# A change to a kernel

A Trainium2 kernel in Tile. Each change is traced through the code before it is run; then its result is given, and at the end why.

## The inputs

From the reference program:

~~~python
D_MODEL = 1024
BATCH = 1
SEQ = 512
DEPTH = 2
SSM_GROUPS = 32
SSM_GROUP_CH = 16
SSM_WIDTH = SSM_GROUPS * SSM_GROUP_CH
SSM_STATE = 64
DT_MIN = 1e-3
DT_MAX = 1e-1
ATTN_HEADS = 4
ATTN_HEAD_DIM = 64
ATTN_V_DIM = 2 * ATTN_HEAD_DIM
QK_WIDTH = ATTN_HEADS * 2 * ATTN_HEAD_DIM
ATTN_WIDTH = ATTN_HEADS * ATTN_V_DIM
Q_BLOCK = 128
NEG_BIG = -1e30
IN_SIZES = (SSM_WIDTH, QK_WIDTH, QK_WIDTH, ATTN_WIDTH, D_MODEL, D_MODEL)
IN_WIDTH = sum(IN_SIZES)
IN_SPLITS = [int(s) for s in np.cumsum(IN_SIZES)[:-1]]
PEER_HEADS = 8
PEER_N_KEYS = 128
PEER_N_EXPERTS = PEER_N_KEYS * PEER_N_KEYS
PEER_KEY_DIM = 256
PEER_HALF = PEER_KEY_DIM // 2
PEER_TOPK = 16
PEER_TOKEN_BLOCK = 128
RMS_EPS = 1e-6
kernel_name = 'hybrid_s5_diffattn_peer_adaln'
~~~

The reference program's inputs, by name, type and shape:

~~~text
x: float32 [1, 512, 1024]
c: float32 [1, 1024]
ada_w: float32 [2, 1024, 6144]
ada_b: float32 [2, 6144]
norm1_w: float32 [2, 1024]
norm2_w: float32 [2, 1024]
w_in: float32 [2, 1024, 4096]
ssm_log_dt: float32 [2, 32]
ssm_a_re: float32 [2, 32, 64]
ssm_a_im: float32 [2, 32, 64]
ssm_b_re: float32 [2, 32, 64, 16]
ssm_b_im: float32 [2, 32, 64, 16]
ssm_c_re: float32 [2, 32, 16, 64]
ssm_c_im: float32 [2, 32, 16, 64]
ssm_d: float32 [2, 32, 16]
ssm_glu_w: float32 [2, 512, 2048]
q_norm_w: float32 [2, 64]
k_norm_w: float32 [2, 64]
lambda_q1: float32 [2, 64]
lambda_k1: float32 [2, 64]
lambda_q2: float32 [2, 64]
lambda_k2: float32 [2, 64]
subln_w: float32 [2, 128]
attn_up_w: float32 [2, 512, 1024]
w_out: float32 [2, 1024, 1024]
peer_wq: float32 [2, 1024, 2048]
peer_k1: float32 [2, 128, 128]
peer_k2: float32 [2, 128, 128]
peer_u: float32 [2, 16384, 1024]
peer_v: float32 [2, 16384, 1024]
~~~

## The kernel

This version passes the check below. Parts that the changes do not touch are left out, as marked.

~~~python
import math
from contextlib import ExitStack, contextmanager
import concourse.bass as bass
import concourse.tile as tile
from concourse import mybir
from concourse._compat import with_exitstack
from concourse.masks import make_identity
F32 = mybir.dt.float32
F32R = mybir.dt.float32r
BF16 = mybir.dt.bfloat16
I32 = mybir.dt.int32
U32 = mybir.dt.uint32
# ... lines 13 to 15 left out
DEPTH = 2
D = 1024
SEQ = 512
NK = 128
NEXP = NK * NK
HEADS = 4
PH = 8
TOPK = 16
EPS = 1e-6
NEG = -3.4028235e38
RND = 12582912.0
TABW = 1024 + 512 + 128
DENSE = (1, 2, 3)
# ... lines 29 to 40 stand in the diff
def run(stream):
    for _ in stream:
        pass
@with_exitstack
def trunk(ctx, tc, x, c, ada_w, ada_b, n1, n2, w_in, log_dt, a_re, a_im, b_re, b_im, c_re, c_im, dsk,
          glu_w, qn, kn, lam, subln, up_w, w_out, wq, pk, u_tab, v_tab, u_t, out):
    nc = tc.nc
    V, S, G, T = nc.vector, nc.scalar, nc.gpsimd, nc.tensor
    ctx.enter_context(nc.allow_non_contiguous_dma(reason="small layout loads"))
    const = ctx.enter_context(tc.tile_pool(name="const", bufs=1))
    dram = ctx.enter_context(tc.tile_pool(name="dram", bufs=1, space=bass.MemoryType.DRAM))
    keep = ctx.enter_context(tc.tile_pool(name="keep", bufs=1))
    wp = ctx.enter_context(tc.tile_pool(name="wp", bufs=4))
    sgp = ctx.enter_context(tc.tile_pool(name="sgp", bufs=3))
    sm = ctx.enter_context(tc.tile_pool(name="sm", bufs=3))
    @contextmanager
    def phase(name, sb, psum):
        with ExitStack() as st:
            yield [st.enter_context(tc.tile_pool(name=name + n, bufs=b)) for n, b in sb] + [
                st.enter_context(tc.tile_pool(name=name + n, bufs=b, space=bass.MemoryType.PSUM)) for n, b in psum]
# ... lines 61 to 66 left out
    ones = const.tile([128, 128], F32, name="ones")
    V.memset(ones, 1.0)
    iota128 = const.tile([128, 128], F32, name="iota128")
    G.iota(iota128, pattern=[[1, 128]], base=0, channel_multiplier=0, allow_small_or_imprecise_dtypes=True)
# ... lines 71 to 73 left out
    G.affine_select(out=causal, in_=causal, pattern=[[-1, 128]], compare_op=ALU.is_ge, fill=-1e30, base=0,
                    channel_multiplier=1)
    xm = [dram.tile([SEQ, D], F32, name=f"xm{l}") for l in range(DEPTH)]
# ... lines 77 to 80 left out
    wd = [dram.tile([8 * NT, 128, 128, 16], F32, name=f"wd{l}") for l in range(DEPTH)]
# ... lines 82 to 84 left out
    csil = const.tile([128, 8], F32, name="csil")
    S.activation(csil, ccol, AF.Tanh, scale=0.5)
    V.tensor_scalar(csil, csil, 0.5, 0.5, op0=ALU.mult, op1=ALU.add)
    V.tensor_tensor(csil, csil, ccol, op=ALU.mult)
    mags, carries, dcols, lams, pks, cols = [], [], [], [], [], []
    def layer_consts(l):
# ... lines 91 to 102 left out
        nc.scalar.dma_start(lt, lam[l:l + 1].to_broadcast([128, 4, 64]))
        V.tensor_tensor(lt[:, 0:2], lt[:, 0:2], lt[:, 2:4], op=ALU.mult)
        l2 = sm.tile([128, 2], F32, name="l2")
        V.reduce_sum(l2, lt[:, 0:2], axis=AX.X)
        S.activation(l2, l2, AF.Exp)
        nl = keep.tile([128, 1], F32, name=f"nlam{l}")
        V.tensor_tensor(nl, l2[:, 1:2], l2[:, 0:1], op=ALU.subtract)
        V.tensor_scalar(nl, nl, linit, None, op0=ALU.subtract)
        lams.append(nl)
# ... lines 112 to 118 stand in the diff
            return sm.tile([128, 16], F32, name=f"t16_{cnt[0]}", bufs=1)
        def tt(o, a, b, op):
            V.tensor_tensor(o, a, b, op=op)
        lr, li, dt = t16(), t16(), t16()
# ... lines 123 to 125 left out
        G.tensor_tensor(dt, ebase, dt, op=ALU.pow)
        mag = keep.tile([128, 16], F32, name=f"mag{l}")
        tt(mag, lr, dt, ALU.mult)
        G.tensor_tensor(mag, ebase, mag, op=ALU.pow)
# ... lines 130 to 136 left out
        V.tensor_scalar(n, n, RND, None, op0=ALU.subtract)
        c1, c2 = 6.28125, 1.9350051879882812e-3
        c3 = 2 * math.pi - c1 - c2
        for cc in (c1, c2, c3):
            V.scalar_tensor_tensor(th, n, -cc, th, op0=ALU.mult, op1=ALU.add)
        hv, z, sn, cs = n, t16(), t16(), t16()
        V.tensor_scalar(hv, th, 0.5, None, op0=ALU.mult)
# ... lines 144 to 150 left out
        V.scalar_tensor_tensor(sn, sn, 1.0, hv, op0=ALU.add, op1=ALU.mult)
        poly(cs, [-1.0 / f(14), 1.0 / f(12), -1.0 / f(10), 1.0 / f(8), -1.0 / f(6), 1.0 / f(4), -1.0 / f(2)])
        ct, st_ = t16(), t16()
        V.scalar_tensor_tensor(st_, cs, 1.0, sn, op0=ALU.add, op1=ALU.mult)
        V.tensor_scalar(st_, st_, 2.0, None, op0=ALU.mult)
# ... lines 156 to 160 left out
        V.tensor_scalar(nr, nr, 1.0, None, op0=ALU.subtract)
# ... lines 162 to 168 left out
        tt(fr, fr, t1, ALU.add)
# ... lines 170 to 172 left out
        tt(fi, fi, t1, ALU.subtract)
        tt(fi, fi, den, ALU.mult)
        def b16(a):
            return a.unsqueeze(2).to_broadcast([128, 16, 16])
        bri = tp.tile([128, 2, 16, 16], F32, name="bri", tag="zq")
# ... lines 178 to 184 stand in the diff
        tt(bb[:, 1], bri[:, 1], b16(fr), ALU.mult)
        tt(t2, bri[:, 0], b16(fi), ALU.mult)
# ... lines 187 to 193 stand in the diff
                    V.tensor_copy(blk[64 * h:64 * h + 64, :, j, 32 * j + 16 * h:32 * j + 16 * h + 16],
                                  bb[64 * h:64 * h + 64, k].rearrange("p (s j) h -> p s j h", j=4)[:, :, j])
            for q in range(4):
                tr = ptr()
                for j in range(4):
                    T.transpose(tr[:, 128 * j:128 * j + 128], blk[:, q, j], ident)
                bo = tp.tile([128, 2, 256], F32, name="bo", tag="wT")
                S.copy(bo, tr.rearrange("p (a n) -> p a n", a=2))
                nc.sync.dma_start(tabd[l][2 * q:2 * q + 2, :, 1024 + 256 * k:1280 + 256 * k].rearrange("a p n -> p a n"),
                                  bo)
                yield
# ... lines 205 to 211 stand in the diff
            V.tensor_copy(ctv[sl, :, :, 0, 16 * h:16 * h + 16], cri[sl, 0].rearrange("p (a s) h -> p a s h", s=2))
            V.tensor_scalar(ctv[sl, :, :, 1, 16 * h:16 * h + 16], cri[sl, 1].rearrange("p (a s) h -> p a s h", s=2),
                            -1.0, None, op0=ALU.mult)
        nc.sync.dma_start(tabd[l][:, :, 1536:].rearrange("a p n -> p a n"),
# ... lines 216 to 223 stand in the diff
            w = 1
            while w < 256:
                lr_ = er[:, :, w - 1:w].to_broadcast([128, 2, w])
                li_ = ei[:, :, w - 1:w].to_broadcast([128, 2, w])
                tt(er[:, :, w:2 * w], er[:, :, 0:w], lr_, ALU.mult)
                tt(tmp[:, :, 0:w], ei[:, :, 0:w], li_, ALU.mult)
                tt(er[:, :, w:2 * w], er[:, :, w:2 * w], tmp[:, :, 0:w], ALU.subtract)
                tt(ei[:, :, w:2 * w], ei[:, :, 0:w], lr_, ALU.mult)
                tt(tmp[:, :, 0:w], er[:, :, 0:w], li_, ALU.mult)
                tt(ei[:, :, w:2 * w], ei[:, :, w:2 * w], tmp[:, :, 0:w], ALU.add)
                w *= 2
            nc.sync.dma_start(tabd[l][a, :, 0:1024], e.rearrange("p c s n -> p (c s n)"))
            yield
    def load_w(src, col, rows):
        res = []
        for k in range(rows // 512):
            t = wp.tile([128, 4, 512], F32, name="wt")
# ... lines 241 to 260 stand in the diff
            if j // 2 in (1, 4):
                b = sgp.tile([128, 512], F32, name="sg")[0:1]
                nc.scalar.dma_start(b, (n1 if j < 6 else n2)[l:l + 1, 512 * (j % 2):512 * (j % 2) + 512])
                V.scalar_tensor_tensor(r, r, 1.0, b, op0=ALU.add, op1=ALU.mult)
            nc.scalar.dma_start(md[l][j // 2:j // 2 + 1, 512 * (j % 2):512 * (j % 2) + 512], r)
            yield
    def row(l, j, t):
        nc.scalar.dma_start(t, md[l][j:j + 1].to_broadcast([128, D]))
        return t
    def rstd_of(ss, n, width):
        r = sm.tile([128, 16], F32, name="rstd")
# ... lines 272 to 278 stand in the diff
        uT = fp.tile([128, 4, SEQ], F32, name="uT")
        yT = fp.tile([128, 4, SEQ], F32, name="yT")
        attT = fp.tile([128, HEADS, SEQ], F32, name="attT")
# ... lines 282 to 288 stand in the diff
            return trp.tile([128, 512], F32, name="tr")
        def but():
            return bup.tile([128, 512], F32, name="bu")
        def sgt():
            return sgp.tile([128, 512], F32, name="sg")
# ... lines 294 to 296 left out
        def tok(i):
            return slice(128 * i, 128 * i + 128)
        def to_T(src, i, put):
            for k in range(0, 8, 4):
                tr = trt()
# ... lines 302 to 304 left out
        def put_mod(o):
            def put(k, i, tr):
                for j in range(4):
# ... lines 308 to 310 left out
                    else:
                        S.activation(hT[:, k + j, tok(i)], tr[:, j], AF.Identity, bias=sh, scale=s1)
            return put
        def put_copy(k, i, tr):
            S.copy(hT[:, k:k + 4, tok(i)], tr)
        def normed(xt, xn):
            ss = sm.tile([128, 1], F32, name="ss")
            S.activation(xn, xt, AF.Square, accum_out=ss)
            r = rstd_of(ss, D, 1)
            V.tensor_scalar(xn, xt, r, None, op0=ALU.mult)
# ... lines 321 to 328 stand in the diff
                yield
        def zmm(w, act, i, nk):
            p = mmt()
            for k in range(nk):
                T.matmul(p, act[:, k, tok(i)], w[k], start=(k == 0), stop=(k == nk - 1))
            return p
        def z_u():
            w = load_w(w_in[l], 0, D)
# ... lines 337 to 342 left out
        def ssm(hf):
            mag, cr = mags[l], carries[l]
            hs = slice(256 * hf, 256 * hf + 256)
            for q in range(4):
                xs, tabs = [], []
                for a in (2 * q, 2 * q + 1):
                    tab = tp.tile([128, 2048], F32, name="tab")
                    nc.sync.dma_start(tab[:, 0:TABW], tabd[l][a])
                    tabs.append(tab)
                    er, ei = tab[:, 0:512], tab[:, 512:1024]
                    bbv = tab[:, 1024:1536].rearrange("p (k s n) -> p k s n", k=2, s=2)
                    bu = []
                    for k in range(2):
                        p = but()
                        for s in range(2):
# ... lines 358 to 365 stand in the diff
                    V.tensor_tensor(wt[:, 1], bu[0], ei, op=ALU.mult)
                    G.tensor_tensor(vt[:, 0], vt[:, 0], wt[:, 0], op=ALU.add)
                    G.tensor_tensor(vt[:, 1], vt[:, 1], wt[:, 1], op=ALU.subtract)
                    for k in range(2):
                        for s in range(2):
                            st = 2 * a + s
                            V.tensor_tensor_scan(yt[:, k, 256 * s:256 * s + 256],
                                                 mag[:, st:st + 1].to_broadcast([128, 256]),
# ... lines 374 to 386 left out
                for b in range(2):
                    ctv = tabs[b][:, 1536:1664].rearrange("p (s k n) -> p s k n", s=2, k=2)
# ... lines 389 to 393 left out
                yy = tp.tile([128, 256], F32, name="yy")
# ... lines 395 to 397 left out
        def qkv():
            for which in (2, 3, 1):
                w = load_w(w_in[l], 512 * which, D)
                for i in range(4):
                    p = zmm(w, hT, i, 8)
                    if which == 3:
                        S.copy(vv[:, i], p)
                        yield
                        continue
                    dst, cidx = ((kT, 1), (qT, 0))[which == 1]
                    zq = tp.tile([128, 512], F32, name="zq")
                    S.activation(zq, p, AF.Square)
                    ss8 = sm.tile([128, 8], F32, name="ss8")
                    V.reduce_sum(ss8, zq.rearrange("p (g n) -> p g n", g=8), axis=AX.X)
                    r = rstd_of(ss8, 64, 8)
                    V.tensor_tensor(zq.rearrange("p (g n) -> p g n", g=8), p.rearrange("p (g n) -> p g n", g=8),
                                    r.unsqueeze(2).to_broadcast([128, 8, 64]), op=ALU.mult)
                    tr = trt()
                    for h in range(HEADS):
                        T.transpose(tr[:, 128 * h:128 * h + 128], zq[:, 128 * h:128 * h + 128], ident)
                    S.mul(dst[:, :, tok(i)], tr.rearrange("p (h n) -> p h n", h=HEADS), cols[l][:, cidx:cidx + 1])
                    yield
        def attention(i):
            nk = 128 * (i + 1)
            ops = atp.tile([128, 512], F32, name="at")
            for h in range(HEADS):
                sc = scp.tile([128, 2, 512], F32, name="sc")
                for k in range(2):
                    T.matmul(sc[:, k, :nk], qT[64 * k:64 * k + 64, h, tok(i)], kT[64 * k:64 * k + 64, h, :nk],
                             start=True, stop=True)
                V.tensor_tensor(sc[:, :, nk - 128:nk], sc[:, :, nk - 128:nk],
                                causal.unsqueeze(1).to_broadcast([128, 2, 128]), op=ALU.add)
                nm = sm.tile([128, 2], F32, name="nm")
                V.tensor_reduce(nm, sc[:, :, :nk], axis=AX.X, op=ALU.max, negate=True)
                pe = tp.tile([128, 2, 512], F32, name="pe", bufs=1)
                sums = sm.tile([128, 2], F32, name="sums")
                for k in range(2):
                    S.activation(pe[:, k, :nk], sc[:, k, :nk], AF.Exp, bias=nm[:, k:k + 1],
                                 accum_out=sums[:, k:k + 1])
                rc = sm.tile([128, 2], F32, name="rc")
                V.reciprocal(rc, sums)
                V.tensor_tensor(rc[:, 1:2], rc[:, 1:2], lams[l], op=ALU.mult)
                S.mul(pe[:, 1, :nk], pe[:, 1, :nk], rc[:, 1:2])
                V.scalar_tensor_tensor(pe[:, 0, :nk], pe[:, 0, :nk], rc[:, 0:1], pe[:, 1, :nk], op0=ALU.mult,
                                       op1=ALU.add)
                tr = trt()
                for b in range(i + 1):
                    T.transpose(tr[:, 128 * b:128 * b + 128], pe[:, 0, 128 * b:128 * b + 128], ident)
                wT = tp.tile([128, 512], F32, name="wT")
                S.copy(wT[:, :nk], tr[:, :nk])
                for b in range(i + 1):
                    T.matmul(ops[:, 128 * h:128 * h + 128], wT[:, 128 * b:128 * b + 128],
                             vv[:, b, 128 * h:128 * h + 128], start=(b == 0), stop=(b == i))
                yield
            oo = tp.tile([128, 512], F32, name="zq")
            S.activation(oo, ops, AF.Square)
            ss4 = sm.tile([128, 4], F32, name="ss4")
            V.reduce_sum(ss4, oo.rearrange("p (g n) -> p g n", g=4), axis=AX.X)
            r = rstd_of(ss4, 128, 4)
            V.tensor_tensor(oo.rearrange("p (g n) -> p g n", g=4), ops.rearrange("p (g n) -> p g n", g=4),
                            r.unsqueeze(2).to_broadcast([128, 4, 128]), op=ALU.mult)
            tr = trt()
            for h in range(HEADS):
                T.transpose(tr[:, 128 * h:128 * h + 128], oo[:, 128 * h:128 * h + 128], ident)
            S.mul(attT[:, :, tok(i)], tr.rearrange("p (h n) -> p h n", h=HEADS), cols[l][:, 2:3])
            yield
        def gate_s(tiles, mg):
            for n in range(2):
                w = load_w(w_in[l], 2048 + 512 * n, D)
                for i in tiles:
# ... lines 468 to 474 stand in the diff
                wv = load_w(glu_w[l], 512 * n, 512)
                wg = load_w(glu_w[l], 1024 + 512 * n, 512)
                for i in tiles:
                    pg = zmm(wg, yT, i, 4)
                    sg = sgt()
                    S.activation(sg, pg, AF.Sigmoid)
# ... lines 481 to 487 stand in the diff
                wu = load_w(up_w[l], 512 * n, 512)
                for i in tiles:
                    pg = zmm(wa, hT, i, 8)
                    sg = sgt()
                    S.activation(sg, pg, AF.Sigmoid)
# ... lines 493 to 514 stand in the diff
                to_T(xn, i, put_mod(2))
                if i in DENSE:
                    nc.sync.dma_start(hd[l][:, DENSE.index(i)], hT[:, :, tok(i)])
                else:
                    s2 = row(l, 4, b4())
                    V.tensor_tensor(xn, xn, s2, op=ALU.mult)
                    sh2 = row(l, 3, b4())
                    G.tensor_tensor(xn, xn, sh2, op=ALU.add)
                    nc.sync.dma_start(h0[l], xn)
                yield
        def top16(src, n, vals, ids):
            tmp = tp.tile([128, 256], F32, name="tk")
            V.max(vals[:, 0:8], src)
            V.match_replace(tmp[:, :n], vals[:, 0:8], src, NEG)
            V.max(vals[:, 8:16], tmp[:, :n])
            V.max_index(ids[:, 0:8], vals[:, 0:8], src)
            V.max_index(ids[:, 8:16], vals[:, 8:16], tmp[:, :n])
        def route(tiles, csv, e12, idx):
            t0, n = 128 * tiles[0], 128 * len(tiles)
# ... lines 534 to 540 stand in the diff
                    for k in range(8):
                        T.matmul(pq, w[k][:, o:o + 128], hT[:, k, t0:t0 + n], start=(k == 0), stop=(k == 7))
                    S.copy(pqT[:, s, :n], pq)
                for j, i in enumerate(tiles):
                    pss = but()
                    for s in range(2):
                        T.matmul(pss[:, 128 * s:128 * s + 128], pqT[:, s, tok(j)], pks[l][:, s], start=True, stop=True)
# ... lines 548 to 562 left out
                    V.tensor_copy(ijf, ij)
                    for s in range(2):
                        oh = tp.tile([128, TOPK, TOPK], F32, name="oh")
                        V.tensor_tensor(oh, ijf[:, s].unsqueeze(2).to_broadcast([128, TOPK, TOPK]),
# ... lines 567 to 572 stand in the diff
                mx = sm.tile([128, PH], F32, name="mx")
                V.tensor_copy(mx.unsqueeze(2), g[:, :, 0:1])
                V.tensor_tensor(g, g, mx.unsqueeze(2).to_broadcast([128, PH, TOPK]), op=ALU.subtract)
                S.activation(g, g, AF.Exp)
                sg8 = sm.tile([128, PH], F32, name="sg8")
                V.reduce_sum(sg8, g, axis=AX.X)
                V.reciprocal(sg8, sg8)
                V.tensor_tensor(g, g, sg8.unsqueeze(2).to_broadcast([128, PH, TOPK]), op=ALU.mult)
                if i in idx:
                    e = e12[i]
# ... lines 583 to 597 stand in the diff
            gh = sm.tile([128, 128], F32, name="gh", bufs=2)
            V.tensor_copy(gh, ghi)
            yield
            io = iota128.unsqueeze(1).to_broadcast([128, 8, 128])
            def wide(a, o):
                return a[:, o:o + 8].unsqueeze(2).to_broadcast([128, 8, 128])
# ... lines 604 to 615 stand in the diff
                if b % 2 == 0:
                    stg = tp.tile([128, 128, 16], F32, name="stg", tag="tab")
                for q in range(2):
                    p = but().rearrange("p (t e) -> p t e", t=4)
                    for j in range(4):
                        jj = 4 * q + j
# ... lines 622 to 628 stand in the diff
        mg = {}
# ... lines 630 to 662 stand in the diff
            hx = wp.tile([128, 2, D], F32, name="wt")[:, 0].rearrange("p (k n) -> p k n", k=8)
            nc.sync.dma_start(hx, hd[l][:, d])
# ... lines 665 to 746 stand in the diff
        g2 = row(l, 5, gp.tile([128, D], F32, name="gt"))
        V.tensor_tensor(acc, acc, g2, op=ALU.mult)
# ... lines 749 to 778 stand in the diff
_INS = ['x', 'c', 'ada_w', 'ada_b', 'n1', 'n2', 'w_in', 'log_dt', 'a_re', 'a_im', 'b_re', 'b_im', 'c_re', 'c_im',
        'dsk', 'glu_w', 'qn', 'kn', 'lam', 'subln', 'up_w', 'w_out', 'wq', 'pk', 'u_tab', 'v_tab', 'u_t']
_OUTS = [((SEQ, D), 'float32')]
# ... lines 782 to 805 left out
def kernel(**inputs):
# ... lines 807 to 814 left out
    for name in _INS:
        a = _np.ascontiguousarray(laid[name])
        arrays[f"in_{name}_dram"] = a
        args.append(nc.dram_tensor(f"in_{name}_dram", a.shape, _mybir.dt.from_np(a.dtype), kind="ExternalInput").ap())
    for i, (shape, dtype) in enumerate(_OUTS):
        dt = _mybir.dt.from_np(_np.dtype(dtype))
        args.append(nc.dram_tensor(f"out_{i}_dram", shape, dt, kind="ExternalOutput").ap())
# ... lines 822 to 825 left out
~~~

## The check

Each version is built for the chip and then run in the instruction-level simulator with its race detector on. The run must end, and the outputs must be finite and agree with the reference within bounds. A version can fail by a data race, a semaphore race, a deadlock, NaN or inf, wrong values, a read of memory that it has not written, or a refusal by the build. The simulator fills memory that was never written with NaN and refuses most reads of bytes that still belong to an earlier tile. Tile gives a tile its slot at its first write; tiles of one tag take their slots in the order in which the code first writes them, while other ready work may be reordered; a deadlock over slots is found when the kernel is built.

## Change 1, to the kernel above

~~~diff
--- before.py
+++ after.py
@@ -29,12 +29,14 @@
 NT = len(DENSE)
 ND = 128 * NT
 def interleave(*streams):
+    run(interleaved(*streams))
+def interleaved(*streams):
     live = [[iter(s), n, 0] for s, n in streams]
     while live:
         live.sort(key=lambda e: e[2] / e[1])
         e = live[0]
         try:
-            next(e[0])
+            yield next(e[0])
             e[2] += 1
         except StopIteration:
             live.remove(e)
@@ -112,7 +114,7 @@
         k2 = keep.tile([128, 2, 128], F32, name=f"pk{l}")
         nc.scalar.dma_start(k2, pk[l])
         pks.append(k2)
-    def ssm_tables(l, tp, ptr):
+    def ssm_tables(l, tp, bp, ptr):
         cnt = [0]
         def t16():
             cnt[0] += 1
@@ -178,7 +180,7 @@
         nc.scalar.dma_start(bri[:, 0], b_re[l])
         nc.scalar.dma_start(bri[:, 1], b_im[l])
         bb = tp.tile([128, 2, 16, 16], F32, name="bb", tag="pe", bufs=1)
-        t2 = tp.tile([128, 16, 16], F32, name="t2", tag="sw", bufs=1)
+        t2 = tp.tile([128, 16, 16], F32, name="t2", tag="sw")
         tt(bb[:, 0], bri[:, 0], b16(fr), ALU.mult)
         tt(t2, bri[:, 1], b16(fi), ALU.mult)
         tt(bb[:, 0], bb[:, 0], t2, ALU.subtract)
@@ -187,7 +189,7 @@
         tt(bb[:, 1], bb[:, 1], t2, ALU.add)
         yield
         for k in range(2):
-            blk = tp.tile([128, 4, 4, 128], F32, name="blk", tag="tab")
+            blk = bp.tile([128, 4, 4, 128], F32, name="blk", tag="attT")
             G.memset(blk, 0.0)
             for h in range(2):
                 for j in range(4):
@@ -205,7 +207,7 @@
         cri = tp.tile([128, 2, 16, 16], F32, name="cri", tag="zq")
         nc.scalar.dma_start(cri[:, 0], c_re[l])
         nc.scalar.dma_start(cri[:, 1], c_im[l])
-        ctv = tp.tile([128, 8, 2, 2, 32], F32, name="ctv", tag="sy", bufs=1)
+        ctv = bp.tile([128, 8, 2, 2, 32], F32, name="ctv", tag="attT")
         G.memset(ctv, 0.0)
         for h in range(2):
             sl = slice(64 * h, 64 * h + 64)
@@ -216,8 +218,8 @@
                           ctv.rearrange("p a s k n -> p a (s k n)"))
         yield
         for a in range(8):
-            e = tp.tile([128, 2, 2, 256], F32, name="e", tag="sv", bufs=2 if l == 0 else 1)
-            tmp = tp.tile([128, 2, 128], F32, name="etmp", tag="sw", bufs=1)
+            e = tp.tile([128, 2, 2, 256], F32, name="e", tag="sv")
+            tmp = tp.tile([128, 2, 128], F32, name="etmp", tag="sw")
             er, ei = e[:, 0], e[:, 1]
             V.tensor_copy(er[:, :, 0:1], ct[:, 2 * a:2 * a + 2].unsqueeze(2))
             V.tensor_copy(ei[:, :, 0:1], st_[:, 2 * a:2 * a + 2].unsqueeze(2))
@@ -241,20 +243,25 @@
             nc.sync.dma_start(t, src[512 * k:512 * k + 512, col:col + 512].rearrange("(k p) n -> p k n", p=128))
             res += [t[:, j] for j in range(4)]
         return res
-    def mods(l, chunks, pool, psum, tag, kk=4):
+    def mods(l, chunks, pool, psum, tag, kk=4, cact=None):
         for j in chunks:
-            r = sgp.tile([128, 512], F32, name="sg")
+            r = sgp.tile([128, 512], F32, name="sg") if cact is None else None
             for k in range(8):
                 if k % kk == 0:
                     w = pool.tile([128, kk, 512], F32, name="wt" if kk == 4 else "aw")
                     nc.sync.dma_start(w, ada_w[l, 128 * k:128 * (k + kk), 512 * j:512 * j + 512].rearrange(
                         "(k p) n -> p k n", p=128))
-                if k == 0:
+                if cact is not None:
+                    if k == 0:
+                        p = psum.tile([128, 512], F32, name=tag)
+                    T.matmul(p, cact[:, k], w[:, k % kk], start=(k == 0), stop=(k == 7))
+                elif k == 0:
                     V.tensor_scalar(r, w[:, 0], csil[:, 0:1], None, op0=ALU.mult)
                 else:
                     V.scalar_tensor_tensor(r, w[:, k % kk], csil[:, k:k + 1], r, op0=ALU.mult, op1=ALU.add)
-            p = psum.tile([128, 512], F32, name=tag)
-            T.matmul(p, ones, r, start=True, stop=True)
+            if cact is None:
+                p = psum.tile([128, 512], F32, name=tag)
+                T.matmul(p, ones, r, start=True, stop=True)
             r = sgp.tile([128, 512], F32, name="sg")[0:1]
             nc.scalar.dma_start(r, ada_b[l:l + 1, 512 * j:512 * j + 512])
             V.tensor_tensor(r, p[0:1], r, op=ALU.add)
@@ -272,7 +279,7 @@
         V.tensor_scalar(r[:, :width], ss, 1.0 / n, EPS, op0=ALU.mult, op1=ALU.add)
         G.tensor_tensor(r[:, :width], r[:, :width], nhalf[:, :width], op=ALU.pow)
         return r[:, :width]
-    def front(l, xsrc, fp, tp, mmp, bup, trp, scp, atp, spec):
+    def front(l, xsrc, xtiles, fp, tp, mmp, bup, trp, scp, atp, spec):
         kT = fp.tile([128, HEADS, SEQ], F32, name="kT")
         vv = fp.tile([128, 4, 512], F32, name="vv")
         qT = fp.tile([128, HEADS, SEQ], F32, name="qT")
@@ -282,7 +289,7 @@
         hT = fp.tile([128, 8, SEQ], F32, name="hT")
         mcol = sm.tile([128, 4, 8], F32, name="mcol", bufs=1)
         def b4():
-            return tp.tile([128, D], F32, name="b4", bufs=6)
+            return tp.tile([128, D], F32, name="b4", bufs=5)
         def mmt():
             return mmp.tile([128, 512], F32, name="mm")
         def trt():
@@ -321,8 +328,11 @@
         def norm1():
             load_cols(0, 0)
             for i in range(4):
-                xt = b4()
-                nc.sync.dma_start(xt, xsrc[tok(i)])
+                if i in xtiles:
+                    xt = xtiles[i]
+                else:
+                    xt = b4()
+                    nc.sync.dma_start(xt, xsrc[tok(i)])
                 xn = b4()
                 normed(xt, xn)
                 to_T(xn, i, put_mod(0))
@@ -358,8 +368,8 @@
                             T.matmul(p[:, 256 * s:256 * s + 256], bbv[:, k, s], uT[:, q, hs], start=True, stop=True)
                         bu.append(p)
                     vt = tp.tile([128, 2, 512], F32, name="sv")
-                    wt = tp.tile([128, 2, 512], F32, name="sw", bufs=1)
-                    yt = tp.tile([128, 2, 512], F32, name="sy", bufs=1)
+                    wt = tp.tile([128, 2, 512], F32, name="sw")
+                    yt = tp.tile([128, 2, 512], F32, name="sy")
                     V.tensor_tensor(vt[:, 0], bu[0], er, op=ALU.mult)
                     V.tensor_tensor(wt[:, 0], bu[1], ei, op=ALU.mult)
                     V.tensor_tensor(vt[:, 1], bu[1], er, op=ALU.mult)
@@ -468,7 +478,7 @@
                     if n == 0:
                         mg[i] = b4()
                     S.activation(mg[i][:, 512 * n:512 * n + 512], zmm(w, hT, i, 8), AF.Sigmoid)
-                    yield
+                yield
         def branches(tiles, mg):
             for n in range(2):
                 sl = slice(512 * n, 512 * n + 512)
@@ -481,7 +491,7 @@
                     G.tensor_tensor(sg, sg, mg[i][:, sl], op=ALU.mult)
                     pv = zmm(wv, yT, i, 4)
                     V.tensor_tensor(mg[i][:, sl], pv, sg, op=ALU.mult)
-                    yield
+                yield
             for n in range(2):
                 sl = slice(512 * n, 512 * n + 512)
                 wa = load_w(w_in[l], 3072 + 512 * n, D)
@@ -493,22 +503,26 @@
                     pu = zmm(wu, attT, i, 4)
                     V.tensor_tensor(sg, pu, sg, op=ALU.mult)
                     G.tensor_tensor(mg[i][:, sl], mg[i][:, sl], sg, op=ALU.add)
-                    yield
+                yield
         def project(tiles, mg):
             for i in tiles:
                 to_T(mg[i], i, put_copy)
             g1 = row(l, 2, b4())
-            ws = [load_w(w_out[l], 512 * n, D) for n in range(2)]
-            for i in tiles:
-                xt = b4()
-                nc.sync.dma_start(xt, xsrc[tok(i)])
-                for n in range(2):
-                    sl = slice(512 * n, 512 * n + 512)
-                    p = zmm(ws[n], hT, i, 8)
+            xts = {}
+            for n in range(2):
+                sl = slice(512 * n, 512 * n + 512)
+                w = load_w(w_out[l], 512 * n, D)
+                for i in tiles:
+                    if n == 0:
+                        xts[i] = b4()
+                        nc.sync.dma_start(xts[i], xsrc[tok(i)])
+                    p = zmm(w, hT, i, 8)
                     tmp = sgt()
                     V.tensor_tensor(tmp, p, g1[:, sl], op=ALU.mult)
-                    G.tensor_tensor(xt[:, sl], xt[:, sl], tmp, op=ALU.add)
-                    yield
+                    G.tensor_tensor(xts[i][:, sl], xts[i][:, sl], tmp, op=ALU.add)
+                yield
+            for i in tiles:
+                xt = xts[i]
                 nc.sync.dma_start(xm[l][tok(i)], xt)
                 xn = b4()
                 normed(xt, xn)
@@ -534,7 +548,7 @@
             for hp in range(PH):
                 if hp % 2 == 0:
                     w = load_w(wq[l], 256 * hp, D)
-                pqT = tp.tile([128, 2, ND], F32, name="pqT")
+                pqT = tp.tile([128, 2, 256], F32, name="pqT")
                 for s in range(2):
                     pq = mmt()[:, :n]
                     o = 256 * (hp % 2) + 128 * s
@@ -567,6 +581,7 @@
                                         iota16.unsqueeze(1).to_broadcast([128, TOPK, TOPK]), op=ALU.is_equal)
                         G.tensor_tensor(oh, oh, i16f[:, s].unsqueeze(1).to_broadcast([128, TOPK, TOPK]), op=ALU.mult)
                         V.reduce_sum(e12[i][:, s, hp], oh, axis=AX.X)
+                if hp % 2:
                     yield
             for i in tiles:
                 g = csv[i]
@@ -583,15 +598,15 @@
                     V.scalar_tensor_tensor(e[:, 0], e[:, 0], 128.0, e[:, 1], op0=ALU.mult, op1=ALU.add)
                     V.tensor_scalar(idx[i], e[:, 0], float(l * NEXP), None, op0=ALU.add)
                 yield
-        def gates(i, e12, g):
+        def gates(i, e12, g, slots):
             d = DENSE.index(i)
             tr = trt()
             for k in range(2):
                 T.transpose(tr[:, 128 * k:128 * k + 128], e12[:, k].rearrange("p a b -> p (a b)"), ident)
             T.transpose(tr[:, 256:384], g.rearrange("p a b -> p (a b)"), ident)
-            eg = tp.tile([128, 3, 128], F32, name="eg", tag="pqT")
+            eg = tp.tile([128, 3, 128], F32, name="eg", tag="wT")
             S.copy(eg, tr[:, 0:384].rearrange("p (k n) -> p k n", k=3))
-            ghi = tp.tile([128, 128], F32R, name="ghi", tag="tk")
+            ghi = tp.tile([128, 128], F32R, name="ghi", tag="yy")
             V.tensor_copy(ghi, eg[:, 2])
             glo = sm.tile([128, 128], F32, name="glo", bufs=2)
             V.tensor_tensor(glo, eg[:, 2], ghi, op=ALU.subtract)
@@ -604,12 +619,9 @@
             stg = None
             for b in range(16):
                 o = 8 * b
-                oa = tp.tile([128, 8, 128], F32, name="oa", tag="sw", bufs=1)
+                oa, ob, ah, al = (t[:, b % 2] for t in slots)
                 V.tensor_tensor(oa, wide(eg[:, 0], o), io, op=ALU.is_equal)
-                ob = tp.tile([128, 8, 128], F32R, name="ob", tag="sv")
                 V.tensor_tensor(ob, wide(eg[:, 1], o), io, op=ALU.is_equal)
-                ah = tp.tile([128, 8, 128], F32R, name="ah", tag="sy", bufs=1)
-                al = tp.tile([128, 8, 128], F32R, name="al", tag="pe", bufs=1)
                 for j in range(8):
                     S.mul(ah[:, j], oa[:, j], gh[:, o + j:o + j + 1])
                 G.tensor_tensor(al, oa, wide(glo, o), op=ALU.mult)
@@ -622,7 +634,7 @@
                         T.matmul(p[:, j], ob[:, jj], al[:, jj], start=True, stop=False)
                         T.matmul(p[:, j], ob[:, jj], ah[:, jj], start=False, stop=True)
                     o4 = 8 * (b % 2) + 4 * q
-                    (S.copy if q else V.tensor_copy)(stg[:, :, o4:o4 + 4].rearrange("p e t -> p t e"), p)
+                    (S.copy if q or b % 2 else V.tensor_copy)(stg[:, :, o4:o4 + 4].rearrange("p e t -> p t e"), p)
                 if b % 2:
                     nc.sync.dma_start(wd[l][8 * d + b // 2], stg)
                 yield
@@ -630,33 +642,46 @@
         csv = {i: (keep if i not in DENSE else fp).tile([128, PH, TOPK], F32, name=f"csv{i}_{l}") for i in range(4)}
         e12 = {i: fp.tile([128, 2, PH, TOPK], F32, name=f"e12_{i}") for i in range(4)}
         idx = {i: keep.tile([128, PH, TOPK], I32, name=f"idx{i}_{l}") for i in range(4) if i not in DENSE}
+        def att():
+            for i in range(4):
+                yield from attention(i)
+        def ssms():
+            yield from ssm(0)
+            yield from ssm(1)
+        first, second = (1, 2), (3,)
+        rest = [i for i in range(4) if i not in DENSE]
+        def feed():
+            yield from qkv()
+            yield from att()
         run(norm1())
         spec("normed")
         run(z_u())
-        interleave((ssm(0), 12), (qkv(), 12))
-        first = [i for i in range(4) if i in DENSE]
-        rest = [i for i in range(4) if i not in DENSE]
-        def att(tiles):
-            for i in tiles:
-                yield from attention(i)
-        interleave((ssm(1), 12), (att(first), 15), (gate_s(first, mg), 6))
+        interleave((ssms(), 24), (feed(), 32), (gate_s(first, mg), 2 + 3))
         spec("gates")
         load_cols(3, 2)
-        run(branches(first, mg))
-        run(project(first, mg))
-        def late():
-            yield from att(rest)
-            yield from gate_s(rest, mg)
-            yield from branches(rest, mg)
-            yield from project(rest, mg)
-            yield from route(rest, csv, e12, idx)
+        slots = [fp.tile([128, 2, 8, 128], dt, name=f"oh{k}", tag=tg)
+                 for k, (dt, tg) in enumerate(((F32, "kT"), (F32R, "vv"), (F32R, "qT"), (F32R, "uT")))]
         def routed():
             yield from route(first, csv, e12, idx)
             for i in first:
-                yield from gates(i, e12[i], csv[i])
-        interleave((routed(), 27 + 51), (late(), 32))
+                yield from gates(i, e12[i], csv[i], slots)
+        def late(tiles):
+            yield from gate_s(tiles, mg)
+            yield from branches(tiles, mg)
+            yield from project(tiles, mg)
+        def more():
+            yield from late(second)
+            yield from late(rest)
+        run(branches(first, mg))
+        run(project(first, mg))
+        interleave((routed(), 6 + 34), (more(), 9 + 9))
+        run(route(second, csv, e12, idx))
+        def last():
+            for i in second:
+                yield from gates(i, e12[i], csv[i], slots)
+        interleave((last(), 17), (route(rest, csv, e12, idx), 5))
         return [(csv[i].rearrange("p a b -> p (a b)"), idx[i].rearrange("p a b -> p (a b)")) for i in rest]
-    def dense(l, xsrc, xdst, dp, pacc, psd):
+    def dense(l, xsrc, xdst, dp, pacc, psd, pace, xtiles):
         hh = dp.tile([128, 8, NT, 128], F32R, name="hh", bufs=1)
         hl = dp.tile([128, 8, NT, 128], F32R, name="hl", bufs=1)
         for d in range(NT):
@@ -665,82 +690,105 @@
             S.copy(hh[:, :, d], hx)
             V.tensor_tensor(hl[:, :, d], hx, hh[:, :, d], op=ALU.subtract)
         acc = [[pacc.tile([128, 512], F32, name=f"acc{t}{n}") for n in range(2)] for t in range(NT)]
-        def split(src, name):
+        def split(src, name, eng):
             hi = dp.tile([128, D], F32R, name=name + "h")
             lo = dp.tile([128, D], F32R, name=name + "l")
             S.copy(hi, src)
-            G.tensor_tensor(lo, src, hi, op=ALU.subtract)
-            return hi, lo
-        wt = None
-        for a in range(64):
-            ut = wp.tile([128, 2, D], F32, name="wt")
-            nc.sync.dma_start(ut, u_t[l, a])
-            vt = wp.tile([128, 2, D], F32, name="wt")
-            nc.sync.dma_start(vt, v_tab[l * NEXP + 256 * a:l * NEXP + 256 * a + 256].rearrange("(c p) d -> p c d", p=128))
-            if a % 4 == 0:
-                wt = dp.tile([128, 8 * NT, 8, 16], F32, name="wt8", bufs=2)
-                nc.sync.dma_start(wt, wd[l][:, :, 2 * a:2 * a + 8].rearrange("b p e t -> p b e t"))
-            for cc in range(2):
-                uh, ul = split(ut[:, cc], "u")
-                uh, ul = (t.rearrange("p (k n) -> p k n", k=8) for t in (uh, ul))
-                sp = psd.tile([128, 512], F32, name="s")[:, :ND]
-                for k in range(8):
-                    hk, lk = (t[:, k].rearrange("p a b -> p (a b)") for t in (hh, hl))
-                    T.matmul(sp, ul[:, k], hk, start=(k == 0), stop=False)
-                    T.matmul(sp, uh[:, k], lk, start=False, stop=False)
-                    T.matmul(sp, uh[:, k], hk, start=False, stop=(k == 7))
-                ge = dp.tile([128, ND], F32, name="ge")
-                S.activation(ge, sp, AF.Gelu_apprx_tanh)
-                gv = ge.rearrange("p (b t) -> p b t", t=16)
-                V.tensor_tensor(gv, gv, wt[:, :, 2 * (a % 4) + cc], op=ALU.mult)
-                gh = dp.tile([128, ND], F32R, name="gh")
-                gl = dp.tile([128, ND], F32R, name="gl")
-                S.copy(gh, ge)
-                V.tensor_tensor(gl, ge, gh, op=ALU.subtract)
-                vh, vl = split(vt[:, cc], "v")
-                first, last = a == 0 and cc == 0, a == 63 and cc == 1
-                for t in range(NT):
-                    ts = slice(128 * t, 128 * t + 128)
-                    for n in range(2):
-                        ns = slice(512 * n, 512 * n + 512)
-                        T.matmul(acc[t][n], gl[:, ts], vh[:, ns], start=first, stop=False)
-                        T.matmul(acc[t][n], gh[:, ts], vl[:, ns], start=False, stop=False)
-                        T.matmul(acc[t][n], gh[:, ts], vh[:, ns], start=False, stop=last)
+            return hi, lo, eng.tensor_tensor(lo, src, hi, op=ALU.subtract).ins
+        wts, vts = {}, {}
+        def scores(ch):
+            a, cc = divmod(ch, 2)
+            if cc == 0:
+                ut = wp.tile([128, 2, D], F32, name="wt")
+                nc.sync.dma_start(ut, u_t[l, a])
+                vt = wp.tile([128, 2, D], F32, name="wt")
+                nc.sync.dma_start(vt, v_tab[l * NEXP + 256 * a:l * NEXP + 256 * a + 256].rearrange(
+                    "(c p) d -> p c d", p=128))
+                vts[a] = (ut, vt)
+            if ch % 8 == 0:
+                wt = dp.tile([128, 8 * NT, 8, 16], F32, name="wt8")
+                nc.sync.dma_start(wt, wd[l][:, :, ch:ch + 8].rearrange("b p e t -> p b e t"))
+                wts[ch // 8] = wt
+            uh, ul, last = split(vts[a][0][:, cc], "u", G)
+            pace[0] = last
+            uh, ul = (t.rearrange("p (k n) -> p k n", k=8) for t in (uh, ul))
+            sp = psd.tile([128, 512], F32, name="s")[:, :ND]
+            for k in range(8):
+                hk, lk = (t[:, k].rearrange("p a b -> p (a b)") for t in (hh, hl))
+                T.matmul(sp, ul[:, k], hk, start=(k == 0), stop=False)
+                T.matmul(sp, uh[:, k], lk, start=False, stop=False)
+                T.matmul(sp, uh[:, k], hk, start=False, stop=(k == 7))
+            ge = dp.tile([128, ND], F32, name="ge", bufs=3)
+            S.activation(ge, sp, AF.Gelu_apprx_tanh)
+            gv = ge.rearrange("p (b t) -> p b t", t=16)
+            V.tensor_tensor(gv, gv, wts[ch // 8][:, :, ch % 8], op=ALU.mult)
+            gh = dp.tile([128, ND], F32R, name="gh", bufs=3)
+            gl = dp.tile([128, ND], F32R, name="gl", bufs=3)
+            S.copy(gh, ge)
+            V.tensor_tensor(gl, ge, gh, op=ALU.subtract)
+            vh, vl, pace[1] = split(vts[a][1][:, cc], "v", V)
+            return gh, gl, vh, vl
+        def values(ch, gh, gl, vh, vl):
+            first, last = ch == 0, ch == 127
+            for t in range(NT):
+                ts = slice(128 * t, 128 * t + 128)
+                for n in range(2):
+                    ns = slice(512 * n, 512 * n + 512)
+                    T.matmul(acc[t][n], gl[:, ts], vh[:, ns], start=first, stop=False)
+                    T.matmul(acc[t][n], gh[:, ts], vl[:, ns], start=False, stop=False)
+                    T.matmul(acc[t][n], gh[:, ts], vh[:, ns], start=False, stop=last)
+        pend = []
+        for ch in range(128):
+            pend.append(scores(ch))
+            if ch >= 1:
+                values(ch - 1, *pend[ch - 1])
             yield
+        values(127, *pend[127])
         for t in range(NT):
             i = DENSE[t]
-            xt = wp.tile([128, 2, D], F32, name="wt")[:, 0]
+            xg = wp.tile([128, 2, D], F32, name="wt")
+            xt = xg[:, 0]
             nc.sync.dma_start(xt, xsrc[128 * i:128 * i + 128])
-            g2 = row(l, 5, wp.tile([128, 2, D], F32, name="wt")[:, 0])
+            g2 = row(l, 5, xg[:, 1])
             for n in range(2):
                 sl = slice(512 * n, 512 * n + 512)
                 V.tensor_tensor(g2[:, sl], acc[t][n], g2[:, sl], op=ALU.mult)
-                G.tensor_tensor(xt[:, sl], xt[:, sl], g2[:, sl], op=ALU.add)
+                V.tensor_tensor(xt[:, sl], xt[:, sl], g2[:, sl], op=ALU.add)
             nc.sync.dma_start(xdst[128 * i:128 * i + 128], xt)
-    def sparse(l, i, r, xsrc, xdst, gp, rp):
+            xtiles[i] = xt
+    def sparse(l, i, r, xsrc, xdst, gp, rp, pace):
         g, idx = r
         act = sm.tile([128, 128], F32, name="act", bufs=1)
         junk = rp.tile([128, D], BF16, name="junk")
         h2 = rp.tile([128, D], F32, name="h2")
         nc.sync.dma_start(h2, h0[l])
+        acc = rp.tile([128, D], F32, name="acc")
+        yield
+        tiles = []
         def gather(tab, k):
             t = gp.tile([128, D], F32, name="gt")
-            G.indirect_dma_start(out=t, out_offset=None, in_=tab,
-                                 in_offset=bass.IndirectOffsetOnAxis(ap=idx[:, k:k + 1], axis=0))
-            return t
-        for k in range(128):
-            t = gather(u_tab, k)
-            V.scalar_tensor_tensor(junk, t, 1.0, h2, op0=ALU.mult, op1=ALU.mult, accum_out=act[:, k:k + 1])
-            yield
-        S.activation(act, act, AF.Gelu_apprx_tanh)
-        V.tensor_tensor(act, act, g, op=ALU.mult)
-        acc = rp.tile([128, D], F32, name="acc")
-        for k in range(128):
-            t = gather(v_tab, k)
-            if k == 0:
-                V.tensor_scalar(acc, t, act[:, k:k + 1], None, op0=ALU.mult)
-            else:
-                V.scalar_tensor_tensor(acc, t, act[:, k:k + 1], acc, op0=ALU.mult, op1=ALU.add)
+            with tc.issue_after(pace[0]):
+                G.indirect_dma_start(out=t, out_offset=None, in_=tab,
+                                     in_offset=bass.IndirectOffsetOnAxis(ap=idx[:, k:k + 1], axis=0))
+            tiles.append(t)
+        def use(n):
+            with tc.issue_after(pace[1]):
+                t, k = tiles[n], n % 128
+                if n < 128:
+                    V.scalar_tensor_tensor(junk, t, 1.0, h2, op0=ALU.mult, op1=ALU.mult, accum_out=act[:, k:k + 1])
+                elif k == 0:
+                    V.tensor_scalar(acc, t, act[:, k:k + 1], None, op0=ALU.mult)
+                else:
+                    V.scalar_tensor_tensor(acc, t, act[:, k:k + 1], acc, op0=ALU.mult, op1=ALU.add)
+            if n == 127:
+                S.activation(act, act, AF.Gelu_apprx_tanh)
+                V.tensor_tensor(act, act, g, op=ALU.mult)
+        lag = 3
+        for n in range(256 + lag):
+            if n < 256:
+                gather(u_tab if n < 128 else v_tab, n % 128)
+            if n >= lag:
+                use(n - lag)
             yield
         xt = gp.tile([128, D], F32, name="gt")
         nc.sync.dma_start(xt, xsrc[128 * i:128 * i + 128])
@@ -749,30 +797,34 @@
         V.tensor_tensor(xt, xt, acc, op=ALU.add)
         nc.sync.dma_start(xdst[128 * i:128 * i + 128], xt)
     layer_consts(0)
+    xtiles = {}
     for l in range(DEPTH):
         xs = x if l == 0 else xe[l - 1]
         xo = out if l == DEPTH - 1 else xe[l]
         with phase(f"f{l}", [("fp", 1), ("tp", 2)], [("mm", 2), ("bu", 2), ("tr", 1), ("sc", 1), ("at", 1)]) as (
                 fp, tp, mmp, bup, trp, scp, atp):
             if l == 0:
-                run(mods(0, range(4), wp, mmp, "mm"))
+                cact = fp.tile([128, 8, 128], F32, name="cact", tag="yT")
+                V.tensor_copy(cact, csil.unsqueeze(2).to_broadcast([128, 8, 128]))
+                run(mods(0, range(4), wp, mmp, "mm", cact=cact))
             def spec(where):
                 if l > 0:
                     return
                 if where == "normed":
-                    run(ssm_tables(0, tp, lambda: trp.tile([128, 512], F32, name="tr")))
+                    run(ssm_tables(0, tp, fp, lambda: trp.tile([128, 512], F32, name="tr")))
                 else:
                     run(mods(0, range(4, 12), wp, mmp, "mm"))
-            rs = front(l, xs, fp, tp, mmp, bup, trp, scp, atp, spec)
+            rs = front(l, xs, xtiles, fp, tp, mmp, bup, trp, scp, atp, spec)
         with phase(f"d{l}", [("dp", 2), ("gp", 5), ("rp", 1), ("ap", 1), ("aw", 3)],
                    [("pacc", 1), ("psd", 2)]) as (dp, gp, rp, ap, aw, pacc, psd):
-            streams = [(dense(l, xm[l], xo, dp, pacc, psd), 64)]
+            pace, xtiles = [None, None], {}
+            streams = [(dense(l, xm[l], xo, dp, pacc, psd, pace, xtiles), 128)]
             for i, r in zip([i for i in range(4) if i not in DENSE], rs):
-                streams.append((sparse(l, i, r, xm[l], xo, gp, rp), 256 * 1.5))
+                streams.append((sparse(l, i, r, xm[l], xo, gp, rp, pace), 262))
             if l + 1 < DEPTH:
                 def ahead():
                     layer_consts(l + 1)
-                    yield from ssm_tables(l + 1, ap, lambda: psd.tile([128, 512], F32, name="s"))
+                    yield from ssm_tables(l + 1, ap, ap, lambda: psd.tile([128, 512], F32, name="s"))
                     yield from mods(l + 1, range(12), aw, psd, "s", kk=2)
                 streams.append((ahead(), 34))
             interleave(*streams)
~~~

### Trace

1. Hunks in order.
- `interleave` becomes `run(interleaved(...))`, a generator.
- `ssm_tables` gains `bp`; `blk` and `ctv` move to tag "attT"; `t2`, `etmp` and `e` take pool-default bufs.
- `mods` gains `cact`, which accumulates in PSUM directly.
- `front` gains `xtiles`; `b4` goes from 6 to 5 slots; "sw" and "sy" go to 2.
- Yields in `gate_s`, `branches`, `project` and `route` become coarser; `project` loops n outside i; `pqT` shrinks.
- `gates` takes `slots` on tags kT, vv, qT, uT; `eg` moves to "wT", `ghi` to "yy".
- The order of `front` changes: first=(1,2), second=(3,), rest=[0].
- `dense` is split into `scores`/`values`, one chunk late, with `pace` and `xtiles`; `sparse` lags by 3.
- The driver passes the new names.

2. Generator: `yield next(e[0])` stands inside the `try`, so an exhausted stream raises StopIteration there and is removed. `run` is a module global, called only later. Sound.

3. `cact`: is the product the same? The old sum was r[p,n] = Σk csil[p,k]·w[p,k,n], then `ones`. The new matmul has lhsT `cact[:, k]` = csil[p,k] in all 128 columns, start at k=0 and stop at k=7, so each output row is Σp,k csil·w. `p` is made at k=0, before its first use. With `cact` given, `r` is None until the `sgp` row is made. Its 4 KiB fit under "yT" (8 KiB), and chunks 0..3 finish reading it before `yT` is written in `ssm`. Values agree.

4. Tag "attT", 1 slot in fp: blk k=0, blk k=1, ctv, then attT. Could attT take the slot first? It is declared in `front`, but its first write is `S.mul(attT...)` in `attention`, long after `spec("normed")`. Each blk is read last by its transposes, before the next memset. In ap the same tag holds only blk, blk, ctv. "sw" holds t2 and then etmp, with t2's last read before the first etmp. No cycle.

5. `b4` with 5 slots. norm1 uses pairs at most. `gate_s(first)` takes mg1 and mg2; `project` adds g1, xts1, xts2: five. Then `xn` is a sixth: which slot is free? mg1 and mg2 were last read by `to_T(mg[i], i, put_copy)`, traced earlier, so xn1 and xn2 take them. For tile 3: mg3, g1, xts3, xn3. For tile 0: mg0, g1, xts0, xn0, s2, sh2; mg0 and g1 are dead before s2. At most four are live. `route` lines 548-562 are left out, though the visible parts use no b4.

6. wp, 4 slots. In the first interleave qkv holds two tiles of `w` over its yields; `gate_s` loads two and uses both within its step: four. When qkv reloads, its own older pair is dead. In `more` beside `routed`, branches need wa (2) and wu (1), all within one step; `route` yields at `if hp % 2:`, so its pair is dead at each yield; `project` yields after w's last use. Code order is itself a valid order, so no wait runs backwards.

7. `slots`: [128,2,8,128] is 8 KiB, equal to kT, vv, qT, uT. Does anything read those afterwards? `feed` contains all of qkv and attention(0..3), `ssms` both halves, and the interleave ends before the first gate write. `branches` reads yT, attT, hT only. For b=0 half 0 is written, b=1 half 1, b=2 half 0 again; oa, ob and al are written whole and ah over j=0..7, before the matmuls of that b. Tile orders the rewrite after those matmuls' reads. On b=15 half 1, and the next tile begins again at half 0. `glo` and `gh` have two slots and one live pair.

8. eg on "wT" (1.5 KiB in 2 KiB): attention is over. ghi on "yy": ssm is over. "tk" is now left to `route`, which runs beside the gates. stg on "tab" has two slots and one live at a time. PSUM tags bu, mm and tr are taken and drained within one step.

9. hT and tokens. route(first): t0=128, n=256, tiles 1 and 2; pqT [128,2,256] fits n, and tok(j) stops at 256. `gate_s(second)` reads tok(3), which project(first) has not overwritten. route(second): t0=384, n=128. route(rest): t0=0. hd and wd are written for d=0,1,2 before the dense phase reads them.

10. Dense. Trip 0: scores(0), no values, yield. Trip 1: scores(1), values(0). Middle, ch=64: vh/vl reuse the slots of ch=62, whose values(62) were traced in trip 63. Last: scores(127), values(126), yield, values(127). start is ch==0 and stop ch==127, each of six accumulators in its own bank; with psd's two that is eight. `wts[ch // 8]` covers ch..ch+7 and index ch%8 equals the old 2·(a%4)+cc. vts needs ut and vt: four slots hold two a's, and both are dead after cc=1.

11. `pace`: could it be None at a gather? All ratios start at 0 and dense is first in the stable sort, so scores(0) sets both entries; the first sparse step only loads h2 and yields. pace[0] is a GpSimd subtract, the gathers go out on GpSimd; pace[1] is a VectorE subtract, and `use` runs on VectorE. Each edge points to an earlier traced instruction, so none is circular. Gather n comes before use n-3; at most four rows are live against gp's five. n=127 gives the Gelu after act's last column, and n=128 initialises acc. Trip 258 uses v row 127.

12. `xtiles`: three xg tiles in wp survive into layer 1. Who takes wp between? Layer 1 has no mods in the front phase; `ahead` uses aw; norm1 comes before z_u's load_w. xt holds the sum before `xtiles[i] = xt`, and normed only reads it. Tile 0 is still loaded from xsrc. The loop rebinds xtiles, and front(1) gets layer 0's dict.

13. Operands: the xt add now runs on VectorE with SBUF operands; g2's multiply has one PSUM input. `lo` by VectorE reads SBUF, which is allowed. That is also legal for the ScalarE copies out of PSUM for odd b.

14. Space. Front: sw +4, sy +4, b4 -4, pqT -2: +2 KiB. Dense: ge, gh, gl +4.5, ctv sharing -4: +0.5 KiB. The Trainium skill gives about 208 KiB usable per partition; left-out tiles keep the total from being formed, and the growth is small.

15. Weighing: no printed line shows a fault. The riskiest new access is the slots written over kT/vv/qT/uT, closed by the interleave over `ssms()` and `feed()` ending first; next are the xtiles in wp, closed by norm1 preceding z_u. The remaining doubt is the unseen space total. A pass is forecast.

Verdict before the run: it passes the check (chance of passing: 80 in 100).

### Result

The version passed the check.

## Why change 1 passed

A near version deadlocked:

~~~text
DeadlockException: Deadlock detected!
Tile wt_3478 (needed by I-3479, InstDMACopy from kernel.py::243) is waiting for a slot of tag 'wt' (without tag= or offset=, a tile's tag is its name) of pool 'wp' (bufs=4); all of that tag's slots are held by wt_3305, wt_3307, wt_3371, wt_3373.
If the tiles on a line above must be live at the same time, raise bufs= for their tag or give some of them another tag.
  line 868, in kernel: with _tile.TileContext(nc) as tc:
~~~

From that version to this one (the hunks that bear on the fault; one other is left out):

~~~diff
--- before.py
+++ after.py
@@ -479,5 +479,5 @@
                         mg[i] = b4()
                     S.activation(mg[i][:, 512 * n:512 * n + 512], zmm(w, hT, i, 8), AF.Sigmoid)
-                    yield
+                yield
         def branches(tiles, mg):
             for n in range(2):
@@ -492,5 +492,5 @@
                     pv = zmm(wv, yT, i, 4)
                     V.tensor_tensor(mg[i][:, sl], pv, sg, op=ALU.mult)
-                    yield
+                yield
             for n in range(2):
                 sl = slice(512 * n, 512 * n + 512)
@@ -504,20 +504,24 @@
                     V.tensor_tensor(sg, pu, sg, op=ALU.mult)
                     G.tensor_tensor(mg[i][:, sl], mg[i][:, sl], sg, op=ALU.add)
-                    yield
+                yield
         def project(tiles, mg):
             for i in tiles:
                 to_T(mg[i], i, put_copy)
             g1 = row(l, 2, b4())
-            ws = [load_w(w_out[l], 512 * n, D) for n in range(2)]
-            for i in tiles:
-                xt = b4()
-                nc.sync.dma_start(xt, xsrc[tok(i)])
-                for n in range(2):
-                    sl = slice(512 * n, 512 * n + 512)
-                    p = zmm(ws[n], hT, i, 8)
+            xts = {}
+            for n in range(2):
+                sl = slice(512 * n, 512 * n + 512)
+                w = load_w(w_out[l], 512 * n, D)
+                for i in tiles:
+                    if n == 0:
+                        xts[i] = b4()
+                        nc.sync.dma_start(xts[i], xsrc[tok(i)])
+                    p = zmm(w, hT, i, 8)
                     tmp = sgt()
                     V.tensor_tensor(tmp, p, g1[:, sl], op=ALU.mult)
-                    G.tensor_tensor(xt[:, sl], xt[:, sl], tmp, op=ALU.add)
-                    yield
+                    G.tensor_tensor(xts[i][:, sl], xts[i][:, sl], tmp, op=ALU.add)
+                yield
+            for i in tiles:
+                xt = xts[i]
                 nc.sync.dma_start(xm[l][tok(i)], xt)
                 xn = b4()
@@ -578,4 +582,5 @@
                         G.tensor_tensor(oh, oh, i16f[:, s].unsqueeze(1).to_broadcast([128, TOPK, TOPK]), op=ALU.mult)
                         V.reduce_sum(e12[i][:, s, hp], oh, axis=AX.X)
+                if hp % 2:
                     yield
             for i in tiles:
@@ -652,27 +657,28 @@
         spec("normed")
         run(z_u())
-        interleave((ssms(), 24), (feed(), 32), (gate_s(first, mg), 4 + 6))
+        interleave((ssms(), 24), (feed(), 32), (gate_s(first, mg), 2 + 3))
         spec("gates")
         load_cols(3, 2)
         slots = [fp.tile([128, 2, 8, 128], dt, name=f"oh{k}", tag=tg)
                  for k, (dt, tg) in enumerate(((F32, "kT"), (F32R, "vv"), (F32R, "qT"), (F32R, "uT")))]
-        def after(tiles):
-            yield from route(tiles, csv, e12, idx)
-            for i in tiles:
-                if i in DENSE:
-                    yield from gates(i, e12[i], csv[i], slots)
+        def routed():
+            yield from route(first, csv, e12, idx)
+            for i in first:
+                yield from gates(i, e12[i], csv[i], slots)
         def late(tiles):
             yield from gate_s(tiles, mg)
             yield from branches(tiles, mg)
             yield from project(tiles, mg)
+        def more():
+            yield from late(second)
+            yield from late(rest)
         run(branches(first, mg))
         run(project(first, mg))
-        def rest_last():
-            yield from late(rest)
-            yield from route(rest, csv, e12, idx)
-        def more():
-            yield from late(second)
-            yield from interleaved((after(second), 26), (rest_last(), 18))
-        interleave((after(first), 16 + 34), (more(), 10 + 26 + 18))
+        interleave((routed(), 6 + 34), (more(), 9 + 9))
+        run(route(second, csv, e12, idx))
+        def last():
+            for i in second:
+                yield from gates(i, e12[i], csv[i], slots)
+        interleave((last(), 17), (route(rest, csv, e12, idx), 5))
         return [(csv[i].rearrange("p a b -> p (a b)"), idx[i].rearrange("p a b -> p (a b)")) for i in rest]
     def dense(l, xsrc, xdst, dp, pacc, psd, pace, xtiles):
~~~

The likeliest breaking point was tag "wt" of pool `wp`: 4 slots shared by every `load_w` call. The deciding rule comes from the message: when four tiles still to be read hold the slots, a fifth load waits, and a program whose reads of those four lie behind it cannot be built.

In the near version `route` yielded after each tile of each head, so its pair stayed live over the yields of an even `hp`. `gate_s` and `branches` yielded per tile, which keeps their weights live over a yield where they are given more than one tile, as with `first`. `project` held both `load_w` results, 4 tiles, in `ws`. The nested `interleaved((after(second), 26), (rest_last(), 18))` beside `after(first)` could run three such streams. The message shows `wt_3305, wt_3307` and `wt_3371, wt_3373` holding all four while `wt_3478`, loaded in `load_w`'s DMA, waits. It does not name the streams; two suspended streams with a pair each and a third load is likely.

Here `if hp % 2:` puts the yield after a pair's last head, the other yields stand after the tile loop, and `project` loads one pair per `n`. In the late interleave no stream keeps a "wt" tile across a yield. In the first, `qkv` keeps 2 and `gate_s` needs 2 inside one step: four.

The trace in hindsight. The forecast was right. Step 6 decided it: it counted 2 + 2 tiles in the first interleave and, beside `routed`, at most 3 in `branches` with the `route` pair dead at each yield. That is the risk which the near version's message shows. Step 5 left `route`'s unprinted part unread for b4, and step 14 could not form the space total; the pass settles both for the build and the simulator. It settles nothing about the chip.

To carry over. When generator streams sharing one tile tag are interleaved, count the tiles each keeps live at every yield, add the largest load another stream makes in one step, and compare the sum with bufs.
